# Gate, branch and squared-ReLU evictions worked in place in PSUM, with the gate banks released by the Vector engine and a new gate semaphore

A Trainium2 kernel in raw Bass, reviewed for correctness before it was run.

## The reference

~~~python
import math
import jax, jax.numpy as jnp
from jax import lax
import numpy as np
D_MODEL = 1024
BATCH = 1
SEQ = 256
DEPTH = 2
DEC_BATCH = 8
DEC_SEQ = 8
PAST_LEN = 2048
PAGE_SIZE = 128
BRANCH_W = D_MODEL // 2
H_A = 4
DH_A = BRANCH_W // H_A
H_B = 4
DH_B = BRANCH_W // H_B
H_C = 4
DH_C = BRANCH_W // H_C
W_D = BRANCH_W
CONV_W = 3
N_BRANCH = 4
D_FF = 4 * D_MODEL
CHUNK = 64
ROPE_BASE = 10000.0
LN_EPS = 1e-5
NEG_BIG = -1e30
GATE_CLAMP = 1.0 - 1e-6
ALPHA = (2 * DEPTH) ** 0.25
BETA = (8 * DEPTH) ** -0.25
SPLIT_SIZES = (BRANCH_W,) * 4 + (H_A, H_A) + (BRANCH_W,) * 4 + (BRANCH_W,) * 4 + (BRANCH_W,) * 3
P_IN = 15 * BRANCH_W + 2 * H_A
kernel_name = 'hybrid_mlstm_ret_hgrn2_conv_step'
def _split_cols(z):
    parts, off = [], 0
    for s in SPLIT_SIZES:
        parts.append(z[..., off:off + s])
        off += s
    return parts
def _layer_norm(x, g, b):
    xf = x.astype(jnp.float32)
    mu = jnp.mean(xf, -1, keepdims=True)
    xc = xf - mu
    var = jnp.mean(jnp.square(xc), -1, keepdims=True)
    return xc * lax.rsqrt(var + LN_EPS) * g + b
def _head_rms(h, w):
    hn = h * lax.rsqrt(jnp.mean(jnp.square(h), -1, keepdims=True) + LN_EPS)
    return hn.reshape(h.shape[:2] + (-1,)) * w
def _head_ln(h, w):
    hc = h - jnp.mean(h, -1, keepdims=True)
    hn = hc * lax.rsqrt(jnp.mean(jnp.square(hc), -1, keepdims=True) + LN_EPS)
    return hn.reshape(h.shape[:2] + (-1,)) * w
def _rope(x, pos):
    half = x.shape[-1] // 2
    inv = ROPE_BASE ** (-jnp.arange(half, dtype=jnp.float32) / half)
    ang = pos[:, None] * inv[None, :]
    cos = jnp.cos(ang)[None, :, None, :]
    sin = jnp.sin(ang)[None, :, None, :]
    x1, x2 = x[..., :half], x[..., half:]
    return jnp.concatenate([x1 * cos - x2 * sin, x1 * sin + x2 * cos], -1)
def _to_chunks(a, c):
    b, t = a.shape[:2]
    return jnp.moveaxis(a.reshape((b, t // c, c) + a.shape[2:]), 1, 0)
def _from_chunks(a):
    nc, b, c = a.shape[:3]
    return jnp.moveaxis(a, 0, 1).reshape((b, nc * c) + a.shape[3:])
def _mlstm_chunked(q, k, v, ig, lf, C0, n0, m0):
    c = math.gcd(q.shape[1], CHUNK)
    xs = tuple(_to_chunks(a, c) for a in (q, k, v, ig, lf))
    causal = jnp.tril(jnp.ones((c, c), bool))
    def step(carry, inp):
        C, n, m = carry
        qc, kc, vc, ic, fc = inp
        b = jnp.swapaxes(jnp.cumsum(fc, axis=1), 1, 2)
        ic = jnp.swapaxes(ic, 1, 2)
        a = b + m[..., None]
        D = b[..., :, None] - b[..., None, :] + ic[..., None, :]
        D = jnp.where(causal, D, NEG_BIG)
        m_t = jnp.maximum(a, jnp.max(D, -1))
        w_inter = jnp.exp(a - m_t)
        s = jnp.einsum('bthd,bshd->bhts', qc, kc) * jnp.exp(D - m_t[..., None])
        num = (jnp.einsum('bhts,bshd->bthd', s, vc)
               + jnp.einsum('bthk,bhkv->bthv', qc, C) * jnp.swapaxes(w_inter, 1, 2)[..., None])
        den = jnp.sum(s, -1) + jnp.einsum('bthk,bhk->bht', qc, n) * w_inter
        den = jnp.swapaxes(jnp.maximum(jnp.abs(den), jnp.exp(-m_t)), 1, 2)
        h = num / den[..., None]
        bL = b[..., -1]
        g_last = bL[..., None] - b + ic
        m_new = jnp.maximum(bL + m, jnp.max(g_last, -1))
        w_s = jnp.exp(g_last - m_new[..., None])
        dec = jnp.exp(bL + m - m_new)
        C_new = dec[..., None, None] * C + jnp.einsum('bhs,bshk,bshv->bhkv', w_s, kc, vc)
        n_new = dec[..., None] * n + jnp.einsum('bhs,bshk->bhk', w_s, kc)
        return (C_new, n_new, m_new), h
    (C, n, m), hs = lax.scan(step, (C0, n0, m0), xs)
    return _from_chunks(hs), C, n, m
def _retention_chunked(q, k, v, log_gamma, S0):
    c = math.gcd(q.shape[1], CHUNK)
    xs = tuple(_to_chunks(a, c) for a in (q, k, v))
    idx = jnp.arange(c, dtype=jnp.float32)
    rel = idx[:, None] - idx[None, :]
    dec = jnp.where(rel >= 0, jnp.exp(log_gamma[:, None, None] * jnp.maximum(rel, 0.0)), 0.0)
    inter = jnp.swapaxes(jnp.exp(log_gamma[:, None] * (idx + 1.0)[None, :]), 0, 1)[None, :, :, None]
    to_end = jnp.exp(log_gamma[:, None] * (c - 1.0 - idx)[None, :])
    chunk_dec = jnp.exp(log_gamma * c)[None, :, None, None]
    def step(S, inp):
        qc, kc, vc = inp
        s = jnp.einsum('bthd,bshd->bhts', qc, kc) * dec
        o = jnp.einsum('bhts,bshv->bthv', s, vc) + jnp.einsum('bthk,bhkv->bthv', qc, S) * inter
        S_new = chunk_dec * S + jnp.einsum('hs,bshk,bshv->bhkv', to_end, kc, vc)
        return S_new, o
    S, os_ = lax.scan(step, S0, xs)
    return _from_chunks(os_), S
def _gla_chunked(q, k, v, g, S0):
    c = math.gcd(q.shape[1], CHUNK)
    xs = tuple(_to_chunks(a, c) for a in (q, k, v, g))
    causal = jnp.tril(jnp.ones((c, c), bool))[None, :, :, None, None]
    def step(S, inp):
        qc, kc, vc, gc = inp
        Bc = jnp.cumsum(gc, axis=1)
        diff = jnp.where(causal, Bc[:, :, None] - Bc[:, None, :], 0.0)
        wdec = jnp.where(causal, jnp.exp(diff), 0.0)
        A = jnp.einsum('bthk,bshk,btshk->bhts', qc, kc, wdec)
        o = jnp.einsum('bhts,bshv->bthv', A, vc) + jnp.einsum('bthk,bhkv->bthv', qc * jnp.exp(Bc), S)
        BL = Bc[:, -1]
        S_new = jnp.exp(BL)[..., None] * S + jnp.einsum('bshk,bshv->bhkv', kc * jnp.exp(BL[:, None] - Bc), vc)
        return S_new, o
    S, os_ = lax.scan(step, S0, xs)
    return _from_chunks(os_), S
def _short_conv(u, buf, w):
    t = u.shape[1]
    full = jnp.concatenate([buf.astype(u.dtype), u], axis=1)
    y = full[:, 0:t] * w[0]
    for j in range(1, CONV_W):
        y = y + full[:, j:j + t] * w[j]
    return y, full[:, -(CONV_W - 1):]
def _layer(x, pos, st, p, lb):
    (w_in, b_gate_a, norm_a, norm_b, norm_c, conv_w, w_branch, w_gate, b_gate,
     w_out, ln1_g, ln1_b, ln2_g, ln2_b, w_up, w_down) = p
    C0, n0, m0, Sr0, Sh0, buf0 = st
    f32 = jnp.float32
    bsz, t, _ = x.shape
    z = jnp.einsum('btd,dp->btp', x, w_in).astype(f32)
    (q_a, k_a, v_a, o_a, i_a, f_a, q_b, k_b, v_b, g_b,
     q_c, f_c, i_c, g_c, x_d, bg_d, cg_d) = _split_cols(z)
    heads = lambda a, h: a.reshape(bsz, t, h, -1)
    ig = i_a + b_gate_a[:H_A]
    lf = jax.nn.log_sigmoid(f_a + b_gate_a[H_A:])
    hA, C1, n1, m1 = _mlstm_chunked(heads(q_a, H_A), heads(k_a, H_A) * DH_A ** -0.5, heads(v_a, H_A),
                                    ig, lf, C0, n0, m0)
    yA = jax.nn.sigmoid(o_a) * _head_rms(hA, norm_a)
    log_gamma = jnp.log(1.0 - 2.0 ** (-5.0 - jnp.arange(H_B, dtype=f32)))
    qb = _rope(heads(q_b, H_B), pos)
    kb = _rope(heads(k_b, H_B), pos) * DH_B ** -0.5
    hB, Sr1 = _retention_chunked(qb, kb, heads(v_b, H_B), log_gamma, Sr0)
    yB = jax.nn.silu(g_b) * _head_ln(hB, norm_b)
    lbh = lb.reshape(H_C, DH_C)
    fc = heads(f_c, H_C)
    kc = (1.0 - lbh) * jax.nn.sigmoid(-fc)
    log_f = jnp.log1p(-jnp.minimum(kc, GATE_CLAMP))
    hC, Sh1 = _gla_chunked(jax.nn.silu(heads(q_c, H_C)), kc, heads(i_c, H_C), log_f, Sh0)
    yC = jax.nn.silu(g_c) * _head_rms(hC, norm_c)
    yconv, buf1 = _short_conv(cg_d * x_d, buf0, conv_w)
    yD = bg_d * yconv
    branches = jnp.stack([yA, yB, yC, yD], axis=2)
    proj = jnp.einsum('btnw,nwd->btnd', branches, w_branch)
    gates = jax.nn.sigmoid(jnp.einsum('btd,de->bte', x, w_gate) + b_gate).reshape(bsz, t, N_BRANCH, D_MODEL)
    mix = jnp.einsum('btd,de->bte', jnp.sum(gates * proj, axis=2), w_out)
    h = _layer_norm(ALPHA * x + mix, ln1_g, ln1_b)
    ff = jnp.einsum('btf,fd->btd', jnp.square(jax.nn.relu(jnp.einsum('btd,df->btf', h, w_up))), w_down)
    out = _layer_norm(ALPHA * h + ff, ln2_g, ln2_b).astype(x.dtype)
    return out, (C1, n1, m1, Sr1, Sh1, buf1)
def _trunk(x, pos, states, params, lb_all):
    outs = ([], [], [], [], [], [])
    for l in range(DEPTH):
        x, new = _layer(x, pos, tuple(s[l] for s in states), tuple(p[l] for p in params), lb_all[l])
        for lst, s in zip(outs, new):
            lst.append(s)
    return x, tuple(jnp.stack(lst) for lst in outs)
def setup_inputs(seed: int = 0) -> dict:
    key = jax.random.key(seed)
    ks = jax.random.split(key, 32)
    f32 = jnp.float32
    nrm = lambda k, s: jax.random.normal(k, s, f32)
    return {
        'x_prompt': nrm(ks[0], (BATCH, SEQ, D_MODEL)),
        'x_sample': nrm(ks[1], (DEC_BATCH, DEC_SEQ, D_MODEL)),
        'state_mlstm_C': 0.5 * nrm(ks[2], (DEPTH, DEC_BATCH, H_A, DH_A, DH_A)),
        'state_mlstm_n': 0.5 * nrm(ks[3], (DEPTH, DEC_BATCH, H_A, DH_A)),
        'state_mlstm_m': 2.0 + nrm(ks[4], (DEPTH, DEC_BATCH, H_A)),
        'state_ret': nrm(ks[5], (DEPTH, DEC_BATCH, H_B, DH_B, DH_B)),
        'state_hgrn': 0.5 * nrm(ks[6], (DEPTH, DEC_BATCH, H_C, DH_C, DH_C)),
        'state_conv': nrm(ks[7], (DEPTH, DEC_BATCH, CONV_W - 1, W_D)),
        'w_in': nrm(ks[8], (DEPTH, D_MODEL, P_IN)) * D_MODEL ** -0.5,
        'b_mlstm_gate': jnp.concatenate([0.1 * nrm(ks[9], (DEPTH, H_A)),
                                         jnp.linspace(3.0, 6.0, H_A, dtype=f32)[None, :] + 0.1 * nrm(ks[10], (DEPTH, H_A))], axis=-1),
        'norm_a': 1.0 + 0.05 * nrm(ks[11], (DEPTH, BRANCH_W)),
        'norm_b': 1.0 + 0.05 * nrm(ks[12], (DEPTH, BRANCH_W)),
        'norm_c': 1.0 + 0.05 * nrm(ks[13], (DEPTH, BRANCH_W)),
        'lb_c': 0.5 * nrm(ks[14], (DEPTH, H_C * DH_C)),
        'conv_w': nrm(ks[15], (DEPTH, CONV_W, W_D)) * CONV_W ** -0.5,
        'w_branch': nrm(ks[16], (DEPTH, N_BRANCH, BRANCH_W, D_MODEL)) * (BRANCH_W ** -0.5 * BETA),
        'w_gate': nrm(ks[17], (DEPTH, D_MODEL, N_BRANCH * D_MODEL)) * D_MODEL ** -0.5,
        'b_gate': 0.1 * nrm(ks[18], (DEPTH, N_BRANCH * D_MODEL)),
        'w_out': nrm(ks[19], (DEPTH, D_MODEL, D_MODEL)) * (D_MODEL ** -0.5 * BETA),
        'ln1_g': 1.0 + 0.05 * nrm(ks[20], (DEPTH, D_MODEL)),
        'ln1_b': 0.02 * nrm(ks[21], (DEPTH, D_MODEL)),
        'ln2_g': 1.0 + 0.05 * nrm(ks[22], (DEPTH, D_MODEL)),
        'ln2_b': 0.02 * nrm(ks[23], (DEPTH, D_MODEL)),
        'w_up': nrm(ks[24], (DEPTH, D_MODEL, D_FF)) * D_MODEL ** -0.5,
        'w_down': nrm(ks[25], (DEPTH, D_FF, D_MODEL)) * (D_FF ** -0.5 * BETA),
    }
def reference(x_prompt, x_sample, state_mlstm_C, state_mlstm_n, state_mlstm_m, state_ret, state_hgrn,
              state_conv, w_in, b_mlstm_gate, norm_a, norm_b, norm_c, lb_c, conv_w, w_branch, w_gate,
              b_gate, w_out, ln1_g, ln1_b, ln2_g, ln2_b, w_up, w_down):
    f32 = jnp.float32
    params = (w_in, b_mlstm_gate, norm_a, norm_b, norm_c, conv_w, w_branch, w_gate, b_gate,
              w_out, ln1_g, ln1_b, ln2_g, ln2_b, w_up, w_down)
    lb_sm = jax.nn.softmax(lb_c.astype(f32), axis=0)
    lb_all = jnp.cumsum(lb_sm, axis=0) - lb_sm[0]
    bp, tp = x_prompt.shape[:2]
    init = (jnp.zeros((DEPTH, bp, H_A, DH_A, DH_A), f32), jnp.zeros((DEPTH, bp, H_A, DH_A), f32),
            jnp.zeros((DEPTH, bp, H_A), f32), jnp.zeros((DEPTH, bp, H_B, DH_B, DH_B), f32),
            jnp.zeros((DEPTH, bp, H_C, DH_C, DH_C), f32), jnp.zeros((DEPTH, bp, CONV_W - 1, W_D), f32))
    pos_p = jnp.arange(tp, dtype=f32)
    y_prompt, p_states = _trunk(x_prompt, pos_p, init, params, lb_all)
    p_mlstm_C, p_mlstm_n, p_mlstm_m, p_ret, p_hgrn, p_conv = p_states
    ts = x_sample.shape[1]
    pos_s = PAST_LEN + jnp.arange(ts, dtype=f32)
    carried = (state_mlstm_C.astype(f32), state_mlstm_n.astype(f32), state_mlstm_m.astype(f32),
               state_ret.astype(f32), state_hgrn.astype(f32), state_conv.astype(f32))
    y_sample, s_states = _trunk(x_sample, pos_s, carried, params, lb_all)
    s_mlstm_C, s_mlstm_n, s_mlstm_m, s_ret, s_hgrn, s_conv = s_states
    return (y_prompt, y_sample, p_mlstm_C, p_mlstm_n, p_mlstm_m, p_ret, p_hgrn, p_conv,
            s_mlstm_C, s_mlstm_n, s_mlstm_m, s_ret, s_hgrn, s_conv)
_drawn_inputs = setup_inputs
def setup_inputs(seed=0):
    import zlib
    import numpy as np
    out = dict(_drawn_inputs(seed))
    spreads = {}
    factors = {'norm_a': 8.0, 'norm_b': 8.0, 'norm_c': 8.0, 'b_gate': 7.052}
    for name, (base, spread) in spreads.items():
        noise = np.random.default_rng([zlib.crc32(name.encode()), seed]).standard_normal(out[name].shape)
        drawn = base * np.exp(spread * noise) if base else spread * noise
        out[name] = __import__('jax').numpy.asarray(drawn.astype(out[name].dtype))
    for name, factor in factors.items():
        out[name] = (out[name] * factor).astype(out[name].dtype)
    return out
~~~

## The kernel before

This version passed the check below.

Parts that the change does not touch are left out, as marked.

~~~python
from contextlib import ExitStack
import concourse.bass as bass
from concourse import mybir
ALU = mybir.AluOpType
ACT = mybir.ActivationFunctionType
F32 = mybir.dt.float32
F32R = mybir.dt.float32r
BF16 = mybir.dt.bfloat16
U32 = mybir.dt.uint32
P = 128
DEPTH, SEQ, NB, DS = 2, 256, 8, 8
NS = NB * DS
T = SEQ + NS
H = 4
DM = 1024
KD = DM // P
KF = 4 * KD
ALPHA = (2 * DEPTH) ** 0.25
KSCALE = float(P) ** -0.5
EPS = 1e-5
CLAMP = 1.0 - 1e-6
NEG = -1e30
SP4 = 448
TILES = ((0, P), (P, P), (SEQ, NS))
RING = 3
PARTS = 4
BANKS = 3
LEVELS = (4, 8, 16, 32, 64)
PN, PCW, PBG, PLN, PLB = 0, 12, 24, 56, 88
NPAR = 92
# ... lines 31 to 39 left out
CONST_AT, NCONST = const_layout()
def slots_of_layer():
    s = []
    for kind in ("vC", "fC", "qC", "gC", "cD", "xD", "bD", "vA", "qA", "kA", "oA", "ifA"):
        s += [("in", kind, h) for h in range(1 if kind == "ifA" else H)]
    def mixed(n):
        for half in range(2):
            for m in range(4):
                s.append(("gate", n, 4 * half + m))
            for m in range(2):
                s.append(("br", n, 4 * half + 2 * m))
    mixed("C")
    for kind in ("vB", "qB", "kB", "gB"):
# ... lines 53 to 60 left out
SLOTS = slots_of_layer()
NSLOT = len(SLOTS)
IN_COL = {"ifA": 2048, "qA": 0, "kA": 512, "vA": 1024, "oA": 1536, "qB": 2056, "kB": 2568, "vB": 3080, "gB": 3592,
          "qC": 4104, "fC": 4616, "vC": 5128, "gC": 5640, "xD": 6152, "bD": 6664, "cD": 7176}
BRANCH = {"A": 0, "B": 1, "C": 2, "D": 3}
Y_PAIR = {"C": 0, "A": 1, "B": 0, "D": 1}
MIXERS = "CAB"
def tiles_of_layer():
    t = []
    for i, (kind, a, b) in enumerate(SLOTS):
        if kind == "br":
            t += [("br", a, b), ("br", a, b + 1)]
        elif kind != "down" or b == 3:
            t.append((kind, a, b))
        if turns_values(i):
            t.append(("vt", *SLOTS[i - 1][1:]))
    return t
def turns_values(i):
    return i > 0 and SLOTS[i - 1][0] == "in" and SLOTS[i - 1][1][0] == "v"
def sigmoids(tile):
    return tile[0] == "gate" or tile[0] == "in" and tile[1] in ("fC", "qC", "gC", "oA", "gB")
def crossed(i):
    return i > 0 and SLOTS[i][0] == SLOTS[i - 1][0] == "gate"
def frees(tile):
    kind, a, _ = tile
    if kind in ("gate", "vt"):
        return "act"
    return "dve" if kind != "in" or a in ("fC", "qC", "gC", "gB", "xD") else "act"
def hi_engine(c):
    return "dve" if c >= RING and sigmoids(SLOTS[(c - RING) % NSLOT]) else "act"
LTILES = tiles_of_layer()
NTILE = len(LTILES)
def freed(engine, n):
    full, rest = divmod(n, NTILE)
    per = sum(frees(t) == engine for t in LTILES)
    return full * per + sum(frees(t) == engine for t in LTILES[:rest])
def rounded(engine, n):
    return sum(hi_engine(c) == engine for c in range(n))
BEFORE = "before"
PHASES = {
    "c_log": (("dve", BEFORE), ("act", 0), ("dve", 1)),
# ... lines 102 to 122 left out
COST = {"c_log": 1, "c_first": 1, "c_level": 2, "c_last": 4, "a_gate": 1, "a_cum": 1, "a_row": 2, "a_exp": 1,
# ... lines 124 to 127 left out
def schedule_of_layer():
    index = {s: i for i, s in enumerate(SLOTS)}
    last = lambda kind: index[("in", kind, H - 1)]
    chain = [("c_log", "C", h, last("fC") + 1) for h in range(2)]
    chain += [("c_first", "C", h, last("qC") + 1) for h in range(H)]
# ... lines 133 to 159 left out
SCHEDULE = schedule_of_layer()
# ... lines 161 to 192 left out
PHASE_TABLE, PHASES_PER_LAYER = phase_counts()
# ... lines 194 to 201 left out
def mixer_end(n):
    return max(rows[-1][2] for item, rows in zip(SCHEDULE, PHASE_TABLE)
               if item[0] == "mix" and item[2] == n and item[1] in ("fin", "d_split"))
def tiles_in(i):
    kind, _, b = SLOTS[i]
    return 2 if kind == "br" else int(kind != "down" or b == 3) + turns_values(i)
def slot_of_tile():
    return [i for i in range(NSLOT) for _ in range(tiles_in(i))]
TILE_SLOT = slot_of_tile()
# ... lines 211 to 219 left out
HALF = KD // 2
SHIFT_DVE = 3
HEADS_PER_LAYER = 3 * H
def trunk(nc, w, x, cst, par, ifb, st, n0, m0, cb, y_out, sp_out, ss_out, n_out, m_out, c_out):
    with ExitStack() as ctx:
        def sb(name, shape, dt=F32, where=ctx):
            return where.enter_context(nc.sbuf_tensor(name, shape, dt))
        def sem(name):
            return ctx.enter_context(nc.semaphore(name))
# ... lines 229 to 265 left out
        idb = sb("idb", [P, P], BF16)
        prm = sb("prm", [P, DEPTH, NPAR])
        oml = sb("oml", [P, DEPTH, H])
        bif = sb("bif", [2 * H, DEPTH])
# ... lines 270 to 282 left out
        gps = [ctx.enter_context(nc.psum_tensor(f"gps{i}", [P, 512], F32)) for i in range(BANKS)]
        xp = [ctx.enter_context(nc.psum_tensor(f"xp{i}", [P, 512], F32)) for i in range(5)]
        def c_(name, rows=P):
            off, n = CONST_AT[name]
            return con[0:rows, off:off + n]
        ident = c_("ident")
        first_in, const_in, small_in = sem("first_in"), sem("const_in"), sem("small_in")
        x_in = [sem(f"x_in{i}") for i in range(KD // 2)]
        raw_in = [sem(f"raw_in{i}") for i in range(RING)]
        lo_done, slot_done = sem("lo_done"), sem("slot_done")
        hi_done = {"act": sem("hi_done_act"), "dve": sem("hi_done_dve")}
        tile_free = {"act": sem("tile_free_act"), "dve": sem("tile_free_dve")}
        act_part = sem("act_part")
        dve_part = sem("dve_part")
        mix_done = {e: sem(f"mix_done_{e}") for e in ("pe", "act", "dve")}
        setup_dve, setup_act, setup_lb, setup_pool = sem("setup_dve"), sem("setup_act"), sem("setup_lb"), sem("setup_pool")
        x_hi, x_lo = sem("x_hi"), sem("x_lo")
        dve_chain, act_chain = sem("dve_chain"), sem("act_chain")
        mix_split = sem("mix_split")
        ln_half, ln_center, ln_sq, ln_sqsum = sem("ln_half"), sem("ln_center"), sem("ln_sq"), sem("ln_sqsum")
        ln_sum, ln_added = sem("ln_sum"), sem("ln_added")
        ln_mean, ln_shift, ln_shifted = sem("ln_mean"), sem("ln_shift"), sem("ln_shifted")
        ln_var, ln_rstd, ln_scaled, y_ready = sem("ln_var"), sem("ln_rstd"), sem("ln_scaled"), sem("y_ready")
        s_out, small_out, y_sent = sem("s_out"), sem("small_out"), sem("y_sent")
        s_in = [sem("s_in0"), sem("s_in1")]
        block = ctx.enter_context(nc.Block())
        def q_of(n, h):
            return (za if n == "A" else zc)[:, 0, h, :]
        def k_of(n, h):
            return (za if n == "A" else zc)[:, 1, h, :]
        def v_of(n, h, tile):
            rows = TILES[tile][1]
            return (va if n == "A" else vc)[0:rows, h, tile, :]
        def state_of(n, h):
            return H * MIXERS.index(n) + h if n in MIXERS else None
        def blocks(ap, lo, hi, m):
            return ap[:, :, lo:hi].rearrange("p h (b two m) -> p h b two m", two=2, m=m)
# ... lines 320 to 328 left out
        def centered(eng, layer, which, m):
            if m <= HALF:
                eng.wait_ge(ln_center, (HALF + 2) * (2 * layer + which) + m + 1)
            else:
                t = LTILES.index(("down", m, 3) if which else ("out", m, 0))
                eng.wait_ge(tile_free["dve"], freed("dve", layer * NTILE + t + 1))
        def settled(eng, layer, tile, i):
            n = layer * NTILE + tile - tiles_in(i) - crossed(i)
            for e in ("act", "dve"):
                if freed(e, n):
                    eng.wait_ge(tile_free[e], freed(e, n))
        @block.sync
        def _(sp):
            sp.dma_start(raw[:, 0, :, :], w[0, 0]).then_inc(raw_in[0], 16)
            for i in range(KD // 2):
                sp.dma_start(mix[:, 2 * i:2 * i + 2, :], x[:, 2 * i:2 * i + 2, :]).then_inc(x_in[i], 16)
            for c in range(1, RING):
                sp.dma_start(raw[:, c, :, :], w[0, c]).then_inc(raw_in[c], 16)
            sp.dma_start(ident, cst[:, 0:P]).then_inc(first_in, 16)
            sp.dma_start(prm[:, :, :], par).then_inc(first_in, 16)
            for layer in range(DEPTH):
                for i in range(NSLOT):
# ... lines 351 to 382 left out
            for m in range(KD):
                sp.wait_ge(y_ready, m + 1)
                sp.dma_start(y_out[:, m, :], mix[:, m, :]).then_inc(y_sent, 16)
            sp.wait_ge(y_sent, 16 * KD)
            sp.wait_ge(s_out, 32 * DEPTH * HEADS_PER_LAYER)
            sp.wait_ge(small_out, 16 * 3 * DEPTH)
        @block.gpsimd
        def _(pool):
# ... lines 391 to 394 left out
            def shift(q):
                pool.wait_ge(ln_shift, 2 * q + 1)
                for m in range(SHIFT_DVE, KD):
                    pool.wait_ge(ln_sq, KD * q + m + 1)
                    nc.gpsimd.tensor_tensor(mix[:, m, :], mix[:, m, :], sq[:, :], ALU.subtract).then_inc(ln_shifted, 1)
            for c in range(DEPTH * NSLOT):
                if c >= RING and ends_norm((c - RING) % NSLOT) is not None:
                    shift(2 * ((c - RING) // NSLOT) + ends_norm((c - RING) % NSLOT))
                pool.wait_ge(hi_done[hi_engine(c)], rounded(hi_engine(c), c + 1))
                nc.gpsimd.tensor_tensor(wlo[:, c % RING, :, :], raw[:, c % RING, :, :],
                                        whi[:, c % RING, :, :].bitcast(F32), ALU.subtract).then_inc(lo_done, 1)
            shift(2 * DEPTH - 1)
        @block.scalar
        def _(act):
# ... lines 409 to 422 left out
            def evict(layer, i):
                g = layer * NTILE + i
                kind, a, b = LTILES[i]
                bank = gps[g % BANKS]
                ps = bank[:, 0:T]
                t = tt[:, g % BANKS, :]
                if kind in ("br", "out", "down") or a == "xD":
                    return
                act.wait_ge(slot_done, layer * NSLOT + TILE_SLOT[i] + 1)
                free = tile_free["act"]
                if kind == "vt":
                    v = va if a == "vA" else vc
                    nc.scalar.activation(v[:, b, 0:2, :], bank[:, 0:2 * P].rearrange("p (a c) -> p a c", a=2), ACT.Copy)
                    nc.scalar.activation(v[0:NS, b, 2, :], bank[0:NS, 2 * P:3 * P], ACT.Copy).then_inc(free, 1)
                elif kind == "up":
                    nc.scalar.activation(t, ps, ACT.Relu).then_inc(act_part, 1)
                elif sigmoids(LTILES[i]):
                    if kind == "gate":
                        j = KD * BRANCH[a] + b
                        link(nc.scalar.activation(t, ps, ACT.Abs, bias=prm[:, layer, PBG + j:PBG + j + 1]))
                    else:
                        link(nc.scalar.activation(t, ps, ACT.Abs))
                    link(nc.scalar.activation(t, t, ACT.Exp, scale=-1.0))
                    nc.scalar.activation(t, t, ACT.Ln, bias=1.0).then_inc(act_part, 1)
                elif a[0] == "v":
                    nc.scalar.activation(vf[:, b % 2, :], ps, ACT.Copy).then_inc(free, 1)
                elif a == "ifA":
                    nc.scalar.activation(iff_fm[:, :], bank[0:2 * H, 0:T], ACT.Identity,
                                         bias=bif[:, layer:layer + 1]).then_inc(free, 1)
                elif a in ("qA", "kA", "qB", "kB"):
                    dst = (q_of if a[0] == "q" else k_of)(a[1], b)
                    nc.scalar.activation(dst, ps, ACT.Copy, scale=KSCALE if a[0] == "k" else 1.0).then_inc(free, 1)
                else:
                    nc.scalar.activation(bd[:, b, :], ps, ACT.Copy).then_inc(free, 1)
            def evict_second(layer, i):
                if not sigmoids(LTILES[i]):
                    return
                g = layer * NTILE + i
                kind, a, b = LTILES[i]
                t = tt[:, g % BANKS, :]
                seconds[0] += 1
                act.wait_ge(dve_part, seconds[0])
                if kind == "gate":
                    nc.scalar.activation(gt[:, b % 4, :], t, ACT.Exp).then_inc(tile_free["act"], 1)
                elif a == "oA":
                    nc.scalar.activation(za[:, 2, b, :], t, ACT.Exp).then_inc(tile_free["act"], 1)
                else:
                    nc.scalar.activation(t, t, ACT.Exp, scale=-1.0 if a == "fC" else 1.0).then_inc(act_part, 1)
            def phase(stage, n, h, k, layer, done):
                if stage == "c_log":
                    z = z12[:, 0, 2 * h:2 * h + 2, :]
                    done(nc.scalar.activation(z, z, ACT.Ln, scale=-1.0, bias=1.0))
                elif stage == "c_first":
                    nc.scalar.activation(z12[:, 1, h, :], z12[:, 0, h, :], ACT.Exp, scale=-1.0)
                    done(nc.scalar.activation(z12[:, 0, h, :], z12[:, 0, h, :], ACT.Exp))
                elif stage == "c_level":
                    hi = T if LEVELS[h:] and LEVELS[h] == DS // 2 else SEQ
                    z = z12[:, (h + 1) % 2, :, 0:hi]
                    done(nc.scalar.activation(z, z, ACT.Exp))
                elif stage == "c_last":
                    nc.scalar.activation(z12[:, 1, :, :], z12[:, 1, :, :], ACT.Exp)
                    nc.scalar.activation(qw[:, :, :], zc[:, 2, :, SEQ:T], ACT.Exp)
                    done(nc.scalar.activation(dec[:, :, :], zc[:, 2, :, SEQ + DS - 1:T:DS], ACT.Exp))
                elif stage == "a_gate":
                    link(nc.scalar.activation(af[:, :, :], iff[:, :, H:2 * H], ACT.Abs))
                    link(nc.scalar.activation(af[:, :, :], af[:, :, :], ACT.Exp, scale=-1.0))
                    done(nc.scalar.activation(af[:, :, :], af[:, :, :], ACT.Ln, bias=1.0))
                elif stage == "a_exp":
                    nc.scalar.activation(row[:, 0, :], row[:, 0, :], ACT.Exp, scale=-1.0)
                    done(nc.scalar.activation(wi[:, :], wi[:, :], ACT.Exp))
                elif stage == "a_score":
                    nc.scalar.activation(ee[:, 0:256], xp[0][:, 0:256], ACT.Exp, bias=gb[:, 0, h:h + 1])
                    nc.scalar.activation(ee[:, 256:384], xp[0][:, 256:384], ACT.Exp, bias=gb[:, 1, h:h + 1])
                    done(nc.scalar.activation(ee[0:NS, 384:SP4], xp[0][0:NS, 384:SP4], ACT.Exp, bias=gb[0:NS, 2, h:h + 1]))
                elif stage == "num" and k == 1:
                    nc.scalar.activation(kt[:, 0:2, :], xp[0][:, 0:2 * P].rearrange("p (a c) -> p a c", a=2), ACT.Copy)
# ... lines 499 to 508 left out
                elif stage == "fin":
                    link(nc.scalar.activation(rs[:, :], xp[4][:, 0:T], ACT.Ln, scale=1.0 / P, bias=eps[:, 0:1]))
                    done(nc.scalar.activation(rs[:, :], rs[:, :], ACT.Exp, scale=-0.5))
            def squares(layer, which, m):
                for j in {HALF: range(3), HALF + 1: range(3, HALF + 2)}.get(m, range(m, m + 1) if m > HALF else ()):
                    e = KD * (2 * layer + which) + j
                    centered(act, layer, which, j)
                    if j >= BANKS:
                        act.wait_ge(ln_added, (KD - 2) * (2 * layer + which) + max(j - BANKS, 1))
                    nc.scalar.activation(tt[:, j % BANKS, :], mix[:, j, :], ACT.Square).then_inc(ln_sq, 1)
            def layer_norm(layer, which):
                q = 2 * layer + which
# ... lines 521 to 524 left out
                link(nc.scalar.activation(rs[:, :], rs[:, :], ACT.Ln, bias=eps[:, 0:1]))
                nc.scalar.activation(rs[:, :], rs[:, :], ACT.Exp, scale=-0.5).then_inc(ln_rstd, 1)
                for m in range(KD):
                    act.wait_ge(ln_scaled, KD * q + m + 1)
                    bias = prm[:, layer, PLN + 16 * which + 8 + m:PLN + 16 * which + 9 + m]
                    if q == 2 * DEPTH - 1:
                        nc.scalar.activation(mix[:, m, :], mix[:, m, :], ACT.Identity, bias=bias).then_inc(y_ready, 1)
                    else:
                        nc.scalar.activation(xh[:, m, :], mix[:, m, :], ACT.Identity, bias=bias).then_inc(x_hi, 1)
            split_hi(0)
            for k in range(KD):
                act.wait_ge(x_in[k // 2], 16)
                nc.scalar.activation(xh[:, k, :], mix[:, k, :], ACT.Copy).then_inc(x_hi, 1)
            split_hi(1)
            split_hi(2)
            seconds = [0]
            for layer in range(DEPTH):
                tile = 0
                for item, rows in zip(SCHEDULE, PHASE_TABLE):
                    if item[0] == "slot":
# ... lines 545 to 556 left out
                        if layer == 0 and slot_i == H - 1:
                            act.wait_ge(setup_lb, 1)
                            nc.scalar.activation(oml[:, 1, :], oml[:, 0, :], ACT.Exp).then_inc(setup_act, 1)
                            act.wait_ge(setup_dve, 1)
                        if layer == 0 and slot_i == 3 * H - 1:
# ... lines 562 to 576 left out
        def _(dve):
            V = nc.vector
# ... lines 579 to 583 left out
            for k in range(KD):
                dve.wait_ge(x_hi, k + 1)
                V.tensor_tensor(xl[:, k, :], mix[:, k, :], xh[:, k, :].bitcast(F32), ALU.subtract).then_inc(x_lo, 1)
            dve.wait_ge(first_in, 32)
            V.tensor_copy(idb[:, :], ident)
            V.memset(eps[:, :], EPS)
            V.tensor_tensor(oml[:, 0, :], prm[:, 1, PLB:PLB + H], prm[:, 0, PLB:PLB + H], ALU.subtract).then_inc(setup_lb, 1)
            dve.wait_ge(setup_act, 1)
            link(V.tensor_scalar_add(oml[:, 1, :], oml[:, 1, :], 1.0))
# ... lines 593 to 601 left out
            def evict_second(layer, i):
                kind, a, b = LTILES[i]
                if not sigmoids(LTILES[i]) or kind == "gate" or a == "oA":
                    return
                g = layer * NTILE + i
                t = tt[:, g % BANKS, :]
                act_parts[0] += 1
                dve.wait_ge(act_part, act_parts[0])
                if a == "fC":
                    V.tensor_scalar(zc[:, 1, b, :], t, oml[:, layer, b:b + 1], None, ALU.mult).then_inc(tile_free["dve"], 1)
                else:
                    V.tensor_tensor(zc[:, 0 if a == "qC" else 3, b, :], gps[g % BANKS][:, 0:T], t,
                                    ALU.mult).then_inc(tile_free["dve"], 1)
            def evict(layer, i):
                g = layer * NTILE + i
                kind, a, b = LTILES[i]
                if frees(LTILES[i]) != "dve" and not sigmoids(LTILES[i]):
                    return
                ps = gps[g % BANKS][:, 0:T]
                t = tt[:, g % BANKS, :]
                free = tile_free["dve"]
                if kind in ("out", "down"):
                    link(V.tensor_tensor(mix[:, a, :], xh[:, a, :].bitcast(F32), xl[:, a, :].bitcast(F32), ALU.add))
                    if a > HALF:
                        link(V.scalar_tensor_tensor(out=mix[:, a, :], in0=mix[:, a, :], scalar=ALPHA, in1=hh[:, :],
                                                    op0=ALU.mult, op1=ALU.subtract))
                    else:
                        link(V.tensor_scalar(mix[:, a, :], mix[:, a, :], ALPHA, None, ALU.mult))
                if kind in ("br", "out", "down") or a == "xD":
                    dve.wait_ge(slot_done, layer * NSLOT + TILE_SLOT[i] + 1)
                else:
                    act_parts[0] += 1
                    dve.wait_ge(act_part, act_parts[0])
                if kind == "up":
                    link(V.tensor_tensor(t, t, t, ALU.mult))
                    link(V.tensor_copy(ah[:, a, :], t))
                    V.tensor_tensor(al[:, a, :], t, ah[:, a, :].bitcast(F32), ALU.subtract).then_inc(free, 1)
                elif kind in ("out", "down"):
                    V.tensor_tensor(mix[:, a, :], mix[:, a, :], ps, ALU.add).then_inc(free, 1)
                elif kind == "gate":
                    j = KD * BRANCH[a] + b
                    link(V.tensor_scalar(gt[:, b % 4, :], ps, prm[:, layer, PBG + j:PBG + j + 1], 0.0, ALU.add, ALU.min))
                    V.tensor_tensor(t, gt[:, b % 4, :], t, ALU.subtract).then_inc(dve_part, 1)
                elif kind == "br":
                    if a == "C":
                        V.tensor_tensor(mix[:, b, :], ps, gt[:, b % 4, :], ALU.mult).then_inc(free, 1)
                    else:
                        link(V.tensor_tensor(t, ps, gt[:, b % 4, :], ALU.mult))
                        V.tensor_tensor(mix[:, b, :], mix[:, b, :], t, ALU.add).then_inc(free, 1)
                elif a == "xD":
                    V.memset(ud[:, b, 0:2], 0.0)
                    V.tensor_tensor(ud[:, b, 2:2 + SEQ], ps[:, 0:SEQ], bd[:, b, 0:SEQ], ALU.mult)
                    V.tensor_copy(sample_u(b)[:, :, 0:2], cbs[:, layer, b, :, :])
                    V.tensor_tensor(sample_u(b)[:, :, 2:2 + DS], per_seq(ps[:, SEQ:T]), per_seq(bd[:, b, SEQ:T]),
                                    ALU.mult).then_inc(free, 1)
                elif a == "fC":
                    V.scalar_tensor_tensor(out=t, in0=ps, scalar=0.0, in1=t, op0=ALU.max, op1=ALU.add).then_inc(dve_part, 1)
                else:
                    V.scalar_tensor_tensor(out=t, in0=ps, scalar=0.0, in1=t, op0=ALU.min,
                                           op1=ALU.subtract).then_inc(dve_part, 1)
            def split_mix(m):
                V.tensor_copy(ah[:, m, :], mix[:, m, :]).then_inc(mix_split, 1)
                splits[0] += 1
                dve.wait_ge(mix_split, splits[0])
                V.tensor_tensor(al[:, m, :], mix[:, m, :], ah[:, m, :].bitcast(F32), ALU.subtract).then_inc(mix_split, 1)
                splits[0] += 1
            def spans(m):
                return [(0, SEQ)] + ([(SEQ, T)] if m == DS // 2 else [])
            def distances(m, buf):
                for lo, hi in spans(m):
                    b = blocks(zc[:, 2, :, :], lo, hi, m)
                    z = blocks(z12[:, buf, :, :], lo, hi, m)
                    mid = b[:, :, :, 0, m - 1:m].to_broadcast([P, H, (hi - lo) // (2 * m), m])
                    V.tensor_tensor(z[:, :, :, 0, :], mid, b[:, :, :, 0, :], ALU.subtract)
                    last = V.tensor_tensor(z[:, :, :, 1, :], b[:, :, :, 1, :], mid, ALU.subtract)
                return last
            def apply_qk(m, buf):
                for lo, hi in spans(m):
                    z = blocks(z12[:, buf, :, :], lo, hi, m)
                    q = blocks(zc[:, 0, :, :], lo, hi, m)
                    k = blocks(zc[:, 1, :, :], lo, hi, m)
# ... lines 683 to 706 left out
            def phase(stage, n, h, k, layer, done):
                if stage == "c_log" and k == 0:
                    done(V.tensor_scalar(z12[:, 0, 2 * h:2 * h + 2, :], zc[:, 1, 2 * h:2 * h + 2, :], CLAMP, None, ALU.min))
                elif stage == "c_log":
                    for hd in (2 * h, 2 * h + 1):
# ... lines 712 to 857 left out
            def add_squares(layer, which, blocks_):
                q = 2 * layer + which
                for j in blocks_:
# ... lines 861 to 863 left out
                    V.tensor_tensor(rs[:, :], tt[:, 0, :] if j == 1 else rs[:, :], tt[:, j % BANKS, :],
                                    ALU.add).then_inc(ln_added, 1)
            def center(layer, which, m):
                q = 2 * layer + which
                if m == HALF:
                    dve.wait_ge(ln_half, q + 1)
                    for j in range(HALF + 1):
                        V.scalar_tensor_tensor(out=mix[:, j, :], in0=xp[0][:, 0:T], scalar=-1.0 / HALF, in1=mix[:, j, :],
                                               op0=ALU.mult, op1=ALU.add).then_inc(ln_center, 1)
                    V.tensor_scalar(hh[:, :], xp[0][:, 0:T], 1.0 / HALF, None, ALU.mult).then_inc(ln_center, 1)
                    dve.wait_ge(ln_center, (HALF + 2) * (q + 1))
# ... lines 875 to 879 left out
            def layer_norm(layer, which):
# ... lines 881 to 883 left out
                V.scalar_tensor_tensor(out=rs[:, :], in0=xp[2][:, 0:T], scalar=1.0 / DM, in1=hh[:, :],
                                       op0=ALU.mult, op1=ALU.subtract).then_inc(ln_var, 1)
                for m in range(SHIFT_DVE):
                    last = V.tensor_tensor(mix[:, m, :], mix[:, m, :], sq[:, :], ALU.subtract)
                link(last)
                dve.wait_ge(ln_rstd, q + 1)
                last = q == 2 * DEPTH - 1
                for m in range(KD):
                    if m >= SHIFT_DVE:
                        dve.wait_ge(ln_shifted, (KD - SHIFT_DVE) * q + m - SHIFT_DVE + 1)
                    gain = prm[:, layer, PLN + 16 * which + m:PLN + 16 * which + m + 1]
                    V.scalar_tensor_tensor(out=mix[:, m, :], in0=mix[:, m, :], scalar=gain, in1=rs[:, :],
                                           op0=ALU.mult, op1=ALU.mult).then_inc(ln_scaled, 1)
                    if m and not last:
                        low_part(layer, which, q, m - 1)
                if not last:
                    low_part(layer, which, q, KD - 1)
            def low_part(layer, which, q, m):
                bias = prm[:, layer, PLN + 16 * which + 8 + m:PLN + 16 * which + 9 + m]
                dve.wait_ge(x_hi, KD * (q + 1) + m + 1)
                V.scalar_tensor_tensor(out=xl[:, m, :], in0=mix[:, m, :], scalar=bias, in1=xh[:, m, :].bitcast(F32),
                                       op0=ALU.add, op1=ALU.subtract).then_inc(x_lo, 1)
            act_parts, splits = [0], [0]
            dve.wait_ge(setup_pool, 1)
            for layer in range(DEPTH):
                tile = 0
                for item, rows in zip(SCHEDULE, PHASE_TABLE):
                    if item[0] == "slot":
                        slot_i = item[1]
                        earlier = range(tile - tiles_in(slot_i - 1) if slot_i else 0, tile)
                        if not crossed(slot_i):
                            for i in earlier:
                                evict_second(layer, i)
                        split_hi(layer * NSLOT + slot_i + RING)
                        for _ in range(tiles_in(item[1])):
                            if frees(LTILES[tile]) == "dve":
                                n_free = freed("dve", layer * NTILE + tile - (tiles_in(slot_i - 1) if crossed(slot_i) else 0))
                                if n_free:
                                    dve.wait_ge(tile_free["dve"], n_free)
                                if LTILES[tile][0] == "br":
                                    dve.wait_ge(tile_free["act"], freed("act", layer * NTILE + tile))
                            evict(layer, tile)
                            tile += 1
                            if LTILES[tile - 1][0:2] == ("br", "B"):
                                dve.wait_ge(tile_free["dve"], freed("dve", layer * NTILE + tile))
                                split_mix(LTILES[tile - 1][2])
                        if crossed(slot_i):
                            for i in earlier:
                                evict_second(layer, i)
                        if layer == 0 and slot_i == 2 * H - 1:
                            dve.wait_ge(const_in, 16 * (PARTS + 1))
                            dve.wait_ge(small_in, 64)
                            V.tensor_copy(negb[:, :], ee[:, :]).then_inc(setup_dve, 1)
                            dve.wait_ge(setup_dve, 2)
                        m, which = norm_input(slot_i)
                        if m is not None and m:
                            dve.wait_ge(tile_free["dve"], freed("dve", layer * NTILE + tile))
                            if m < HALF:
                                add_block(layer, which, m)
                            else:
                                center(layer, which, m)
# ... lines 945 to 947 left out
                    for k, (engine, before, _) in enumerate(rows):
# ... lines 949 to 951 left out
                        if k == 0:
                            settled(dve, layer, tile, slot_i)
                        phase(*item[1:], k, layer, lambda ins: ins.then_inc(mix_done["dve"], 1))
        @block.tensor
        def _(pe):
            M = nc.tensor.matmul
# ... lines 958 to 961 left out
            def tile_bank(layer, i):
                g = layer * NTILE + i
                if g >= BANKS:
                    e = frees(LTILES[(g - BANKS) % NTILE])
                    pe.wait_ge(tile_free[e], freed(e, g - BANKS + 1))
                return gps[g % BANKS]
            def pair(layer, i, tile):
                c = layer * NSLOT + i
                pe.wait_ge(lo_done, c + 1)
                out = [None, None]
                step = HALF if SLOTS[i][0] == "out" else 1
                for k0 in range(0, KD, step):
                    for j in range(2):
                        if k0 == 0:
                            out[j] = tile_bank(layer, tile - 1 + j)[:, 0:T]
                        hi, lo = whi[:, (c - 1 + j) % RING], wlo[:, (c - 1 + j) % RING]
                        for k in range(k0, k0 + step):
                            if SLOTS[i][0] == "out":
                                pe.wait_ge(mix_split, 2 * KD * layer + 2 * k + 2)
                                xhi, xlo = ah[:, k, :], al[:, k, :]
                            else:
                                pe.wait_ge(x_lo, KD * (2 * layer + (i > 1)) + k + 1)
                                xhi, xlo = xh[:, k, :], xl[:, k, :]
                            last = dense(out[j], hi[:, k, :], lo[:, k, :], xhi, xlo, k == 0, k == KD - 1)
                        if k == KD - 1 and j == 0:
                            last.then_inc(slot_done, 1)
                if turns_values(i):
                    last = turn_values(layer, i, tile)
                last.then_inc(slot_done, 1)
            def turn_values(layer, i, tile):
                bank = tile_bank(layer, tile + 1)
                if layer == 0 and i == 1:
                    pe.wait_ge(first_in, 32)
                pe.wait_ge(tile_free["act"], freed("act", layer * NTILE + tile))
                return turn(bank, vf[:, SLOTS[i - 1][2] % 2, :])
            def slot(layer, i, tile):
# ... lines 998 to 1000 left out
                hi, lo = whi[:, c % RING], wlo[:, c % RING]
                if kind == "br":
                    if b == 0:
                        pe.wait_ge(mix_done["dve"], layer * PHASES_PER_LAYER["dve"] + mixer_end(a))
# ... lines 1005 to 1012 left out
                if kind == "down":
                    out = tile_bank(layer, tile)[:, 0:T] if b == 0 else gps[(layer * NTILE + tile) % BANKS][:, 0:T]
                else:
                    out = tile_bank(layer, tile)[:, 0:T]
                for k in range(KD):
                    if kind == "down":
                        f = KD * b + k
                        if a == 0:
                            up = LTILES.index(("up", f, 0))
                            pe.wait_ge(tile_free["dve"], freed("dve", layer * NTILE + up + 1))
                        xhi, xlo = ah[:, f, :], al[:, f, :]
                        first, end = f == 0, f == KF - 1
                    elif kind == "out":
# ... lines 1026 to 1040 left out
            def layer_norm(layer, which):
# ... lines 1042 to 1044 left out
                centered(pe, layer, which, KD - 1)
                M(xp[1][:, 0:T], ones[:, 1, :], mix[:, KD - 1, :], start=False, stop=True).then_inc(ln_mean, 1)
                pe.wait_ge(ln_added, (KD - 2) * (q + 1))
                M(xp[2][:, 0:T], ones[:, 0, :], rs[:, :], start=True, stop=False)
# ... lines 1049 to 1215 left out
def kernel(x_prompt, x_sample, state_mlstm_C, state_mlstm_n, state_mlstm_m, state_ret, state_hgrn, state_conv,
# ... lines 1217 to 1258 left out
    for name, v in (("w", w), ("x", x), ("cst", constants()), ("par", par), ("ifb", ifb), ("st", st), ("n0", n0),
# ... lines 1260 to 1262 left out
        args.append(nc.dram_tensor("in_" + name, v.shape, F32, kind="ExternalInput").ap())
    outs = {"y": (P, KD, T), "sp": (DEPTH, HEADS_PER_LAYER, P, P), "ss": (DEPTH, HEADS_PER_LAYER, P, NB, P),
            "n": (DEPTH, P, H, 1 + NB), "m": (DEPTH, H, 1 + NB), "c": (DEPTH, P, H, 1 + NB, 2)}
    for name, shape in outs.items():
        args.append(nc.dram_tensor("out_" + name, shape, F32, kind="ExternalOutput").ap())
# ... lines 1268 to 1281 left out
~~~

## The change

The change keeps Vector-engine intermediates in the tile's own PSUM bank, so fewer of its instructions read two SBUF operands. A gate tile gives its bank back after the Vector engine's subtract instead of after the Scalar engine's final exponential, and `gate_ready` tells the branch tiles when each gate value exists. For the last branch, B, the sum is split into `ah` and `al` directly from PSUM, so the separate `split_mix` step and its semaphore go away. The output projection waits on the ordinary tile-free count instead.

~~~diff
--- before.py
+++ after.py
@@ -78,13 +78,16 @@
 def turns_values(i):
     return i > 0 and SLOTS[i - 1][0] == "in" and SLOTS[i - 1][1][0] == "v"
 def sigmoids(tile):
     return tile[0] == "gate" or tile[0] == "in" and tile[1] in ("fC", "qC", "gC", "oA", "gB")
+def gates_before(n):
+    full, rest = divmod(n, NTILE)
+    return 4 * KD * full + sum(t[0] == "gate" for t in LTILES[:rest])
 def crossed(i):
     return i > 0 and SLOTS[i][0] == SLOTS[i - 1][0] == "gate"
 def frees(tile):
     kind, a, _ = tile
-    if kind in ("gate", "vt"):
+    if kind == "vt":
         return "act"
     return "dve" if kind != "in" or a in ("fC", "qC", "gC", "gB", "xD") else "act"
 def hi_engine(c):
     return "dve" if c >= RING and sigmoids(SLOTS[(c - RING) % NSLOT]) else "act"
@@ -297,9 +300,9 @@
         mix_done = {e: sem(f"mix_done_{e}") for e in ("pe", "act", "dve")}
         setup_dve, setup_act, setup_lb, setup_pool = sem("setup_dve"), sem("setup_act"), sem("setup_lb"), sem("setup_pool")
         x_hi, x_lo = sem("x_hi"), sem("x_lo")
         dve_chain, act_chain = sem("dve_chain"), sem("act_chain")
-        mix_split = sem("mix_split")
+        gate_ready = sem("gate_ready")
         ln_half, ln_center, ln_sq, ln_sqsum = sem("ln_half"), sem("ln_center"), sem("ln_sq"), sem("ln_sqsum")
         ln_sum, ln_added = sem("ln_sum"), sem("ln_added")
         ln_mean, ln_shift, ln_shifted = sem("ln_mean"), sem("ln_shift"), sem("ln_shifted")
         ln_var, ln_rstd, ln_scaled, y_ready = sem("ln_var"), sem("ln_rstd"), sem("ln_scaled"), sem("y_ready")
@@ -459,13 +462,15 @@
                     return
                 g = layer * NTILE + i
                 kind, a, b = LTILES[i]
                 t = tt[:, g % BANKS, :]
+                if kind == "gate":
+                    act.wait_ge(tile_free["dve"], freed("dve", g + 1))
+                    nc.scalar.activation(gt[:, b % 4, :], t, ACT.Exp).then_inc(gate_ready, 1)
+                    return
                 seconds[0] += 1
                 act.wait_ge(dve_part, seconds[0])
-                if kind == "gate":
-                    nc.scalar.activation(gt[:, b % 4, :], t, ACT.Exp).then_inc(tile_free["act"], 1)
-                elif a == "oA":
+                if a == "oA":
                     nc.scalar.activation(za[:, 2, b, :], t, ACT.Exp).then_inc(tile_free["act"], 1)
                 else:
                     nc.scalar.activation(t, t, ACT.Exp, scale=-1.0 if a == "fC" else 1.0).then_inc(act_part, 1)
             def phase(stage, n, h, k, layer, done):
@@ -632,23 +637,28 @@
                 else:
                     act_parts[0] += 1
                     dve.wait_ge(act_part, act_parts[0])
                 if kind == "up":
-                    link(V.tensor_tensor(t, t, t, ALU.mult))
-                    link(V.tensor_copy(ah[:, a, :], t))
-                    V.tensor_tensor(al[:, a, :], t, ah[:, a, :].bitcast(F32), ALU.subtract).then_inc(free, 1)
+                    link(V.tensor_tensor(ps, ps, t, ALU.mult))
+                    link(V.tensor_copy(ah[:, a, :], ps))
+                    V.tensor_tensor(al[:, a, :], ps, ah[:, a, :].bitcast(F32), ALU.subtract).then_inc(free, 1)
                 elif kind in ("out", "down"):
                     V.tensor_tensor(mix[:, a, :], mix[:, a, :], ps, ALU.add).then_inc(free, 1)
                 elif kind == "gate":
                     j = KD * BRANCH[a] + b
-                    link(V.tensor_scalar(gt[:, b % 4, :], ps, prm[:, layer, PBG + j:PBG + j + 1], 0.0, ALU.add, ALU.min))
-                    V.tensor_tensor(t, gt[:, b % 4, :], t, ALU.subtract).then_inc(dve_part, 1)
+                    link(V.tensor_scalar(ps, ps, prm[:, layer, PBG + j:PBG + j + 1], 0.0, ALU.add, ALU.min))
+                    V.tensor_tensor(t, ps, t, ALU.subtract).then_inc(free, 1)
                 elif kind == "br":
                     if a == "C":
                         V.tensor_tensor(mix[:, b, :], ps, gt[:, b % 4, :], ALU.mult).then_inc(free, 1)
-                    else:
-                        link(V.tensor_tensor(t, ps, gt[:, b % 4, :], ALU.mult))
-                        V.tensor_tensor(mix[:, b, :], mix[:, b, :], t, ALU.add).then_inc(free, 1)
+                        return
+                    link(V.tensor_tensor(ps, ps, gt[:, b % 4, :], ALU.mult))
+                    if a != "B":
+                        V.tensor_tensor(mix[:, b, :], ps, mix[:, b, :], ALU.add).then_inc(free, 1)
+                        return
+                    link(V.tensor_tensor(ps, ps, mix[:, b, :], ALU.add))
+                    link(V.tensor_copy(ah[:, b, :], ps))
+                    V.tensor_tensor(al[:, b, :], ps, ah[:, b, :].bitcast(F32), ALU.subtract).then_inc(free, 1)
                 elif a == "xD":
                     V.memset(ud[:, b, 0:2], 0.0)
                     V.tensor_tensor(ud[:, b, 2:2 + SEQ], ps[:, 0:SEQ], bd[:, b, 0:SEQ], ALU.mult)
                     V.tensor_copy(sample_u(b)[:, :, 0:2], cbs[:, layer, b, :, :])
@@ -658,14 +668,8 @@
                     V.scalar_tensor_tensor(out=t, in0=ps, scalar=0.0, in1=t, op0=ALU.max, op1=ALU.add).then_inc(dve_part, 1)
                 else:
                     V.scalar_tensor_tensor(out=t, in0=ps, scalar=0.0, in1=t, op0=ALU.min,
                                            op1=ALU.subtract).then_inc(dve_part, 1)
-            def split_mix(m):
-                V.tensor_copy(ah[:, m, :], mix[:, m, :]).then_inc(mix_split, 1)
-                splits[0] += 1
-                dve.wait_ge(mix_split, splits[0])
-                V.tensor_tensor(al[:, m, :], mix[:, m, :], ah[:, m, :].bitcast(F32), ALU.subtract).then_inc(mix_split, 1)
-                splits[0] += 1
             def spans(m):
                 return [(0, SEQ)] + ([(SEQ, T)] if m == DS // 2 else [])
             def distances(m, buf):
                 for lo, hi in spans(m):
@@ -902,9 +906,9 @@
                 bias = prm[:, layer, PLN + 16 * which + 8 + m:PLN + 16 * which + 9 + m]
                 dve.wait_ge(x_hi, KD * (q + 1) + m + 1)
                 V.scalar_tensor_tensor(out=xl[:, m, :], in0=mix[:, m, :], scalar=bias, in1=xh[:, m, :].bitcast(F32),
                                        op0=ALU.add, op1=ALU.subtract).then_inc(x_lo, 1)
-            act_parts, splits = [0], [0]
+            act_parts = [0]
             dve.wait_ge(setup_pool, 1)
             for layer in range(DEPTH):
                 tile = 0
                 for item, rows in zip(SCHEDULE, PHASE_TABLE):
@@ -915,19 +919,17 @@
                             for i in earlier:
                                 evict_second(layer, i)
                         split_hi(layer * NSLOT + slot_i + RING)
                         for _ in range(tiles_in(item[1])):
-                            if frees(LTILES[tile]) == "dve":
-                                n_free = freed("dve", layer * NTILE + tile - (tiles_in(slot_i - 1) if crossed(slot_i) else 0))
+                            if frees(LTILES[tile]) == "dve" and LTILES[tile][0] != "gate":
+                                n_free = freed("dve", layer * NTILE + tile)
                                 if n_free:
                                     dve.wait_ge(tile_free["dve"], n_free)
-                                if LTILES[tile][0] == "br":
-                                    dve.wait_ge(tile_free["act"], freed("act", layer * NTILE + tile))
+                            if LTILES[tile][0] == "br":
+                                gate = LTILES.index(("gate", *LTILES[tile][1:]))
+                                dve.wait_ge(gate_ready, gates_before(layer * NTILE + gate + 1))
                             evict(layer, tile)
                             tile += 1
-                            if LTILES[tile - 1][0:2] == ("br", "B"):
-                                dve.wait_ge(tile_free["dve"], freed("dve", layer * NTILE + tile))
-                                split_mix(LTILES[tile - 1][2])
                         if crossed(slot_i):
                             for i in earlier:
                                 evict_second(layer, i)
                         if layer == 0 and slot_i == 2 * H - 1:
@@ -976,9 +978,10 @@
                             out[j] = tile_bank(layer, tile - 1 + j)[:, 0:T]
                         hi, lo = whi[:, (c - 1 + j) % RING], wlo[:, (c - 1 + j) % RING]
                         for k in range(k0, k0 + step):
                             if SLOTS[i][0] == "out":
-                                pe.wait_ge(mix_split, 2 * KD * layer + 2 * k + 2)
+                                summed = LTILES.index(("br", "B", k))
+                                pe.wait_ge(tile_free["dve"], freed("dve", layer * NTILE + summed + 1))
                                 xhi, xlo = ah[:, k, :], al[:, k, :]
                             else:
                                 pe.wait_ge(x_lo, KD * (2 * layer + (i > 1)) + k + 1)
                                 xhi, xlo = xh[:, k, :], xl[:, k, :]
~~~

## The check

The check is the build for the chip, then a run in the instruction-level simulator with its race detector on. The run must end, and the outputs must be finite and agree with the reference within bounds. The ways it can end:

A. it passes
B. a data race: two accesses to the same memory (SBUF, PSUM or DRAM) that nothing orders, a PSUM bank conflict among them
C. a semaphore race: a wait that different increments can meet, or an increment or clear that is not ordered with a wait and can change what the wait sees
D. deadlock or hang: instructions wait on each other for ever, whether the build finds the cycle, the simulator stops, or the run times out
E. NaN or inf turns up in an output or on the way
F. wrong values: finite, but they differ from the reference by more than the check allows
G. a read of memory that was never written or still holds another tile's data, or an access out of bounds
H. the build refuses the kernel: no space, an operand or instruction that the hardware rules do not allow, or a check of the builder such as low-precision accumulation
I. the chip stops the program with an error

## The review, before the run

**Gate bank.**
- The tensor engine writes the bank. The Scalar engine reads it in `Abs`, and after `Ln` it raises `act_part`.
- The Vector engine waits for that, overwrites `ps` under `link`, then runs `V.tensor_tensor(t, ps, t, ALU.subtract).then_inc(free, 1)`. This is the bank's last access.
- `tile_bank` asks `frees`, which now answers "dve" for a gate, and waits for exactly that increment. The `Abs` read is ordered before it through `act_part`.

**`tt` after the early release.** This deserves close reading, because the bank is free while the Scalar engine still has to read `t`.
- The next writer of that third of `tt` is tile g+3. All first writes there (`Abs`, `Relu`, `Square`) are on the Scalar engine.
- In a run of four gates the order is g0; g1, exp g0; g2, exp g1; g3, exp g2. `Abs` of g3 therefore follows exp g0 in program order.
- Branch tiles used to write `t` from the Vector engine, which would now race. They use `ps` instead.

**`gt`.**
- The Vector engine no longer writes it, so the write-after-read on `gt[:, b % 4, :]` must come from the new wait.
- The Scalar engine waits `freed("dve", g + 1)`. That count includes the branch tiles of the previous half, whose multiplies read the old value.
- Readers wait `gates_before(layer * NTILE + gate + 1)`. This is 32 per layer plus the gates up to and including this one. `("gate", *LTILES[tile][1:])` matches the branch tile's (n, b).

**Counts.**
- `dve_part`: gates no longer raise it. The Scalar engine returns before `seconds[0] += 1`, so the two sides agree.
- `act_part`: a gate still raises it once and is counted once.
- `tile_free["dve"]`: gates raise it in `evict`, in tile order. `fC`, `qC`, `gC` and `gB` raise it in `evict_second`, which runs before the next slot's `evict` unless `crossed`. `crossed` needs two gates, and those have no Vector second step. The increments therefore stay in tile order on one in-order engine.
- `tile_free["act"]`: it loses the gates on both sides, since every wait is computed by `freed`.

**Output projection.**
- `pair` waits for `("br", "B", k)` to be freed. That increment sits on the write of `al`, and the `ah` copy is linked before it.
- The final sum no longer reaches `mix`. `out` overwrites `mix` with `xh + xl`, so no visible code needs it.
- Earlier readers of `ah` (`down` of layer 0) are long past through `slot_done`.

**Same-engine hazards.**
- Every in-place PSUM step that is read next is wrapped in `link`.
- Accumulation into `mix` still waits `n_free`. Gates skip that wait, and they read nothing that an earlier Vector tile wrote without a chain through another engine.

**Hardware rules.**
- Each Vector instruction has one PSUM tensor input. The Trainium skill's PSUM page allows at most one, and requires 4-byte writes, which fp32 meets.
- Vector writes leave the written-bits alone. The next group in the bank begins with its start flag, as `k == 0` and `f == 0` show.
- 320 columns fit a bank.

**Numerics.** `ps * relu(ps)` equals the squared ReLU. The log-sigmoid and the gated sum are the same operations as before.

**Deadlock.** The Scalar engine's new wait is met by the same Vector instruction that used to raise `dve_part`. A branch tile waits only for its own gate. Four gates precede each pair of branch slots, and the Scalar engine reaches the last gate's exponential before it comes to the branch slot.

**Least trust.** `settled` and the branch wait used to imply that the Scalar engine had passed the last gate's exponential, and with it the mixer phases before that exponential. Until the fourth branch tile they now imply only its `Ln`, or the exponential of an earlier gate. A mixer phase that leaned on that by accident would race. The visible phase rows carry explicit dependencies (`("dve", BEFORE), ("act", 0), ("dve", 1)`), counted through `mix_done`, so this looks closed, though most rows are not shown. A leftover use of `mix_split` in omitted lines would fail the build.

Chances: A 86%, B 6%, C 1%, D 2%, E 0.5%, F 2%, G 0.5%, H 2%, I 0%.
Forecast: A

## The result

The version failed with a data race.

~~~text
RaceCondition: Single-core race (core 0)
WRITE(tt) without proper synchronization with prior op READ(tt) which is Activation instruction #329, but this WRITE is only synchronized with Activation instructions through #328.
Prior Instruction I-2397 : ACT Activation wait:S[tile_free_dve]>=39 out=[dt.float32@zc_set+3200:[[5120, 128], [1, 320]]] in=[dt.float32@tt_set+320:[[960, 128], [1, 320]], 0, 1, 0] func=ActivationFunctionType.Exp  update:S[gate_ready]++1
Current Instruction I-2414 : ACT Activation wait:S[slot_done]>=80 out=[dt.float32@tt_set+320:[[960, 128], [1, 320]]] in=[dt.float32@gps1_set:[[512, 128], [1, 320]], dt.float32@prm_set+28:[[184, 128], [1, 1]], 1, 0] func=ActivationFunctionType.Abs  update:S[act_chain]++1
~~~

## The repair

A later version passed the same check. Against the failing version:

~~~diff
--- before.py
+++ after.py
@@ -434,18 +434,20 @@
                 act.wait_ge(slot_done, layer * NSLOT + TILE_SLOT[i] + 1)
                 free = tile_free["act"]
                 if kind == "vt":
                     v = va if a == "vA" else vc
                     nc.scalar.activation(v[:, b, 0:2, :], bank[:, 0:2 * P].rearrange("p (a c) -> p a c", a=2), ACT.Copy)
                     nc.scalar.activation(v[0:NS, b, 2, :], bank[0:NS, 2 * P:3 * P], ACT.Copy).then_inc(free, 1)
                 elif kind == "up":
                     nc.scalar.activation(t, ps, ACT.Relu).then_inc(act_part, 1)
                 elif sigmoids(LTILES[i]):
+                    if g >= BANKS and gates_before(g - BANKS + 1):
+                        act.wait_ge(gate_ready, gates_before(g - BANKS + 1))
                     if kind == "gate":
                         j = KD * BRANCH[a] + b
                         link(nc.scalar.activation(t, ps, ACT.Abs, bias=prm[:, layer, PBG + j:PBG + j + 1]))
                     else:
                         link(nc.scalar.activation(t, ps, ACT.Abs))
                     link(nc.scalar.activation(t, t, ACT.Exp, scale=-1.0))
                     nc.scalar.activation(t, t, ACT.Ln, bias=1.0).then_inc(act_part, 1)
                 elif a[0] == "v":
                     nc.scalar.activation(vf[:, b % 2, :], ps, ACT.Copy).then_inc(free, 1)
~~~

## Why

**The two instructions.** The message can be counted out to single tiles.

- `prm_set+28` is layer 0, column 28. `PBG` is 24, so j = 4, and `BRANCH["A"]` is 0. The current instruction is the `Abs` of `("gate", "A", 4)`.
- The prior one waits `tile_free_dve >= 39`. Tiles freed by the Vector engine are 16 from `fC`, `qC`, `gC` and `xD`, 16 from mixed C, 4 from `gB`, then A gates 0, 1 and 2. That makes 39, so it is the final `Exp` of A gate 2.
- `slot_done >= 80` agrees: 45 + 12 + 16 slots, four gates and two branch slots make 79, and gate 4 is the 80th.

In tiles, A gates 0 to 3 are 89 to 92, branches 0 to 3 are 93 to 96, and gate 4 is 97. Both 91 and 97 leave remainder 1 modulo `BANKS`, so both use `tt[:, 1, :]`. Gate 2's `Exp` reads it and gate 4's `Abs` overwrites it.

**What ordered them before.** The gate's `Exp` raised `tile_free["act"]`, and `frees` said "act" for a gate. `tile_bank` for tile 94 therefore waited for the `Exp` of tile 91, and later `slot_done` values carried that to the Scalar engine. The branch tiles also waited `freed("act", layer * NTILE + tile)`, which covered all four gates.

**What the change lost.** Both routes went.

- The bank of tile 91 is now freed by `V.tensor_tensor(t, ps, t, ALU.subtract).then_inc(free, 1)`, before the `Exp` reads `t`.
- The `Exp` raises only `gate_ready`, and each branch tile waits only for its own gate. Tile 97's bank needs tile 94 (branch 1), whose wait is `gate_ready >= 8 + 2 = 10`. Gate 2's `Exp` is increment 11.

What remains ordered is the `Ln` of gate 3: its `act_part` is waited on before gate 3's subtract, and the tensor engine waits for that subtract. If the Scalar loop handles a crossed slot as the shown Vector loop does, gate 2's `Exp` directly follows that `Ln`. This fits "only synchronized ... through #328" with the read as #329. The Scalar loop and `link` are left out, so the match is inferred.

Both accesses are on the Scalar engine, in program order. For these two instructions the checker does not accept program order alone.

**Why gate 0 against gate 3 was not reported.** Tiles 89 and 92 share `tt` too. On the same reading, gate 0's `Exp` is followed by gate 2's linked `Abs` and `Exp`, whose waits cover everything before them. Gate 2's `Exp` has no such successor before gate 4.

**The repair.** The one added wait is the whole cure. For tile 97 it is `gates_before(95)` = 8 + 4 = 12, which covers gates 2 and 3. It waits for completion of the read itself, so it supplies a real order. It does not block itself: for gate 3 (tile 92) it asks for `gates_before(90)` = 9, gate 0's `Exp`, issued earlier. The guard `g >= BANKS and gates_before(g - BANKS + 1)` only skips waits for nothing. The wait also applies to non-gate sigmoid tiles; whether they need it is not shown.

The in-place PSUM work, the dropped `split_mix` and the new output-projection wait are unchanged in the version that passed. They did not cause the failure.

**Not settled.** C gates 2 and 4 have the same spacing, yet the first report is in A. Mixer phases in omitted lines may order them in C. Gate 5 against gate 3 (tiles 98 and 92) lacks the `gate_ready` order by the same count, but gate 4's linked `Abs` and `Exp` lie between them, so on the reading above that pair is ordered.

## On a chip

Probably only the checker objects: both accesses are on the Scalar engine, and if its loop follows the shown Vector loop, gate 3's `Exp` and a `slot_done` wait lie between the read and the overwrite. The Trainium skill's PSUM page calls the Scalar queue strict FIFO; its VectorE page measures stale data only for a same-engine read after a write, and nothing shown tests a write after a read.

## The review in hindsight

The review looked at the right buffer and accepted the wrong kind of order: "`Abs` of g3 therefore follows exp g0 in program order." It assumed that program order on one engine satisfies the check. The kernel argues against that: it puts `link` between dependent steps of one engine, and the Vector engine waits on its own `tile_free["dve"]`. The review itself looked for `link` under "Same-engine hazards", but not here.

It also traced only a run of four gates. Continuing over the branch tiles gives gate 2 and gate 4 six tiles apart in the same third of `tt`. Following tile 97's bank wait to branch 1 and then to `gate_ready >= 10` shows that increment 11 is not covered.

"Least trust" came close. It saw that the waits no longer imply the last gate's exponential, but looked for the victim among mixer phases and not in the next sigmoid tile's write to `t`. It gave B 6%.

## What to carry to other kernels

When a completion signal moves to an earlier instruction, list every buffer that the later instruction still reads or writes, and find a new wait for each of them, not only for the bank that was released. Do this also where reader and next writer share the Scalar or the Vector engine, because this check does not take program order there as synchronization. Follow the reuse of a rotating buffer across the whole tile sequence, since tiles that skip the buffer lengthen the distance and change which waits lie between.
